# Two-layer conditioned trunk: feed-forward blocks around a retention and convolution mixer

A Trainium2 kernel in Tile, and a series of changes to it. Each change is traced through the code, then its result is given.

The kernel unrolls two layers in Python as a list of steps, each with the weight keys that it needs. `pump` loads weights ahead on nc.sync: wide ones land in three `raw` tiles and are split on ScalarE and VectorE into float32r hi and lo tiles, while ada blocks go straight into `s` slots. `three` multiplies hi·hi, hi·lo and lo·hi into one PSUM accumulation. `mods` and `mod_sample` write the modulated activations hh and hl for two halves of 288 columns, the last 64 being sample columns, and `retention` runs as a background generator advanced by `tick`. Tile derives the ordering from tile accesses, and the slots of the tags raw, hi, lo, s, t, lin and mis limit how far one step runs ahead of another.

## The inputs

The reference program's inputs, by name, type and shape:

~~~text
x_prompt: float32 [1, 512, 1024]
x_sample: float32 [8, 8, 1024]
c_prompt: float32 [1, 1024]
c_sample: float32 [8, 1024]
state_ret: float32 [2, 8, 8, 64, 128]
state_conf: float32 [2, 8, 30, 512]
state_sconv: float32 [2, 8, 2, 512]
w_ada: float32 [2, 1024, 9216]
b_ada: float32 [2, 9216]
g_ffn1: float32 [2, 1024]
w1_a: float32 [2, 1024, 2816]
w3_a: float32 [2, 1024, 2816]
w2_a: float32 [2, 2816, 1024]
g_mix: float32 [2, 1024]
w_in: float32 [2, 1024, 8704]
b_gate: float32 [2, 3072]
ret_gn_g: float32 [2, 1024]
w_ret_out: float32 [2, 1024, 1024]
conf_conv_w: float32 [2, 31, 512]
conf_conv_b: float32 [2, 512]
conf_ln_g: float32 [2, 512]
conf_ln_b: float32 [2, 512]
w_conf_out: float32 [2, 512, 1024]
sc_conv_w: float32 [2, 3, 512]
w_sc_out: float32 [2, 512, 1024]
w_o: float32 [2, 1024, 1024]
g_ffn2: float32 [2, 1024]
w1_b: float32 [2, 1024, 2816]
w3_b: float32 [2, 1024, 2816]
w2_b: float32 [2, 2816, 1024]
g_final: float32 [1024]
~~~

## The kernel

This version passes the check below. Parts that the changes do not touch are left out, as marked.

~~~python
from collections import deque
import numpy as np
import concourse.bass as bass
import concourse.tile as tile
from concourse import mybir
F32 = mybir.dt.float32
F32R = mybir.dt.float32r
I32 = mybir.dt.int32
AF = mybir.ActivationFunctionType
ALU = mybir.AluOpType
PSUM = bass.MemoryType.PSUM
L, D, S, NB, TS = 2, 1024, 512, 8, 8
H, DK, DV = 8, 64, 128
FT = 22
GROUPS = ((0, 6), (6, 8), (14, 8))
HB = 288
NT = 576
NP1 = S - HB
KC = 31
RAW, WB, AHEAD, ADA = 3, 5, 4, 12
POOLK = ((3, 6), (1, 3, 5, 7))
AT = 2
TAPS = 3, 2, 4
SLOTS, TEMPS = 38, 12
V_ADA, V_G1, V_GM, V_G2, V_BG, V_GN, V_CW, V_CB, V_LG, V_LB, V_SW = np.cumsum(
    [0, 72, 8, 8, 8, 24, 8, 124, 4, 4, 4]).tolist()
NV = V_SW + 12
# ... lines 28 to 30 left out
NC = C_ID + 128
T_Q, T_K, T_G, T_CA, T_CB, T_SB, T_SC, T_SX, T_GL = 0, 4, 8, 16, 20, 24, 28, 32, 36
def go(g, n):
    for _ in range(n):
        next(g, None)
def whole(g):
    while True:
        try:
            next(g)
        except StopIteration as e:
            return e.value
class Trunk:
    def __init__(self, nc, tc, d, o, ctx):
        self.nc, self.tc, self.d, self.o = nc, tc, d, o
        pool = lambda name, **k: ctx.enter_context(tc.tile_pool(name=name, **k))
# ... lines 46 to 48 left out
        self.tp = pool("temps", bufs=TEMPS)
        self.pp = pool("psum", bufs=1, space=PSUM)
        self.dp = pool("dram", bufs=1, space=bass.MemoryType.DRAM)
        self.n = 0
        self.steps = []
        self.spare = set()
        self.bg = deque()
        self.rate, self.taps = 1, 3
        self.later = []
        self.quota = 0
        self.ada_sb = None
    def name(self, s):
        self.n += 1
        return f"{s}{self.n}"
    def slot(self, shape, dt=F32, what="s"):
        return self.sp.tile(shape, dt, tag="s", name=self.name(what))
    def temp(self, shape, dt=F32, what="t"):
        return self.tp.tile(shape, dt, tag="t", name=self.name(what))
    def lin(self, n=512):
        return self.pp.tile([128, n], F32, tag="lin", bufs=5, name=self.name("pl"))
    def mis(self, n=512):
        return self.pp.tile([128, n], F32, tag="mis", bufs=3, name=self.name("pm"))
    def source(self, key):
        kind, l, *r = key
        a = self.d[kind][l]
        if kind in ("w2a", "w2b"):
            m, g = r
            f, n = GROUPS[g]
            return a[m][:, f * 128:(f + n) * 128], n * 128
        for i in r:
            a = a[i]
        return a, 1024
    def start(self):
        self.keys = [k for ks, _ in self.steps for k in ks]
        self.at = {k: i for i, k in enumerate(self.keys)}
        assert len(self.at) == len(self.keys)
        self.order = np.cumsum([k[0] not in ("ada", "do") for k in self.keys]).tolist()
        self.raw, self.late, self.split = deque(), deque(), {}
        self.n_dma = self.held = self.whole = self.live = self.cur = 0
    def rest(self):
        while self.late:
            lo, t, hi = self.late.popleft()
            self.nc.vector.tensor_sub(lo, t, hi.bitcast(F32))
    def pump(self, later=False):
        nc = self.nc
        while True:
            went = False
            if self.n_dma < len(self.keys) and self.keys[self.n_dma][0] == "do":
                getattr(self, self.keys[self.n_dma][1])()
                self.n_dma += 1
                went = True
            elif self.n_dma < len(self.keys) and self.keys[self.n_dma][0] == "ada":
                if self.whole < ADA and self.n_dma <= self.cur + 2 * ADA:
                    key = self.keys[self.n_dma]
                    self.split[key] = self.slot([128, 512], what="ada")
                    nc.sync.dma_start(self.split[key], self.source(key)[0])
                    self.n_dma += 1
                    self.whole += 1
                    went = True
            elif self.n_dma < len(self.keys) and self.held < RAW:
                src, n = self.source(self.keys[self.n_dma])
                t = self.wp.tile([128, 1024], F32, tag="raw", bufs=RAW, name=self.name("raw"))
                nc.sync.dma_start(t[:, :n], src)
                self.raw.append((self.n_dma, t, n))
                self.n_dma += 1
                self.held += 1
                went = True
            if self.raw and self.quota and self.order[self.raw[0][0]] <= self.order[self.cur] + AHEAD:
                key = self.keys[self.raw[0][0]]
                spare = key in self.spare
                if spare or self.live < WB:
                    _, t, n = self.raw.popleft()
                    self.quota -= 1
                    if spare:
                        w = [[self.slot([128, 512], F32R, "w") for _ in range(2)] for _ in range(2)]
                    else:
                        w = [[self.wp.tile([128, 1024], F32R, tag=x, bufs=WB, name=self.name(x))] for x in ("hi", "lo")]
                        self.live += 1
                    for i, (hi, lo) in enumerate(zip(*w)):
                        c = slice(512 * i, 512 * i + (512 if spare else n))
                        m = c.stop - c.start
                        nc.scalar.copy(hi[:, :m], t[:, c])
                        self.late.append((lo[:, :m], t[:, c], hi[:, :m]))
                    if not later:
                        self.rest()
                    self.split[key] = w
                    self.held -= 1
                    went = True
            if not went:
                return
    def use(self, key, later=False):
        self.cur = max(self.cur, self.at[key])
        self.pump(later)
        return self.split[key]
    def free(self, key):
        if key[0] == "ada":
            self.whole -= 1
        elif key not in self.spare:
            self.live -= 1
        del self.split[key]
    def tick(self):
        self.pump()
        self.ada_done()
        later, self.later = self.later, []
        for fn in later:
            fn()
        for _ in range(self.rate):
            if not self.bg:
                return
            try:
                next(self.bg[0])
            except StopIteration:
                self.bg.popleft()
    def drain(self):
        while self.bg:
            try:
                next(self.bg[0])
            except StopIteration:
                self.bg.popleft()
    def three(self, ps, w, kk, x, half, first, last):
        mm = self.nc.tensor.matmul
        i, at = divmod(kk, 8 // len(w[0]))
        hi, lo = w[0][i], w[1][i]
        c = slice(at * 128, (at + 1) * 128)
        t = slice(half * HB, (half + 1) * HB)
        mm(ps[:, :HB], hi[:, c], x[0][:, t], start=first, stop=False)
        mm(ps[:, :HB], hi[:, c], x[1][:, t], start=False, stop=False)
        mm(ps[:, :HB], lo[:, c], x[0][:, t], start=False, stop=last)
    def run(self, w, xs, half, k0=0, at=None, hook=None):
        ps = self.lin(HB)
        for i, x in enumerate(xs):
            self.three(ps, w, k0 + i, x, half, i == 0, i == len(xs) - 1)
            if i == at:
                hook()
        return ps
    def split_act(self, hi, lo, src, bias=None):
        nc = self.nc
        nc.scalar.copy(hi, src)
        nc.vector.tensor_sub(lo, src, hi.bitcast(F32))
    def setup(self):
        nc, cp, d = self.nc, self.cp, self.d
        self.cc = cp.tile([128, C_ID], F32, name="cc")
        self.vec = cp.tile([128, L * NV + 8], F32, name="vec")
        self.ones = cp.tile([128, 128], F32, name="ones")
        self.one512 = cp.tile([128, 128], F32, name="one512")
        self.cs = cp.tile([128, 8, 32], F32, name="cs")
        self.hh = cp.tile([128, 8, NT], F32R, name="hh")
        self.hl = cp.tile([128, 8, NT], F32R, name="hl")
        self.ada = [cp.tile([128, 72, 9], F32, name=f"ada{l}") for l in range(L)]
        self.h = [(self.hh[:, k], self.hl[:, k]) for k in range(8)]
        c = self.temp([128, 72])
        nc.sync.dma_start(c, d["c"])
        nc.gpsimd.memset(self.cs, 0.0)
        nc.gpsimd.memset(self.ones, 1.0)
        nc.gpsimd.memset(self.one512, 1.0 / 512)
# ... lines 204 to 209 left out
        self.ident = cp.tile([128, 128], F32, name="ident")
        nc.gpsimd.dma_start(self.vec, d["vec"])
        nc.gpsimd.dma_start(self.ident, d["const"][:, C_ID:C_ID + 128])
        nc.scalar.activation(self.cs[:, :, 0:9], c[:].rearrange("p (k n) -> p k n", n=9), AF.Silu)
    def more_x(self):
        self.nc.sync.dma_start(self.xs, self.d["xs"])
        for k in range(8):
            self.nc.sync.dma_start(self.x[k][:, HB:], self.d["x"][k][:, HB:])
    def v(self, l, at, n):
        return self.vec[:, l * NV + at:l * NV + at + n]
    def ada_unit(self, l, b, k):
        nc = self.nc
        if k == 0:
            self.ada_done()
            self.ps_ada = self.mis(256)
        for i in range(2):
            key = ("ada", l, b, k, i)
            w = self.use(key)
            c, r = k // 4, 2 * (k % 4) + i
            for j in range(4):
                nc.tensor.matmul(self.ps_ada[32 * j:32 * j + 32, 128 * c:128 * c + 128], self.cs[:, r],
                                 w[:, 128 * j:128 * j + 128], start=(r == 0), stop=(r == 7))
            self.free(key)
        if k == 7:
            self.ada_sb = l, b, self.temp([128, 256])
            nc.vector.tensor_copy(self.ada_sb[2], self.ps_ada)
    def ada_done(self):
        if not self.ada_sb:
            return
        nc = self.nc
        l, b, sb = self.ada_sb
        self.ada_sb = None
        pt = self.mis(256)
        for j in range(2):
            nc.tensor.transpose(pt[:, j * 128:(j + 1) * 128], sb[:, j * 128:(j + 1) * 128], self.ident)
        pv = pt[:].rearrange("p (h j r) -> p j h r", h=2, j=4)
        for s, k, i, n in (((SH1, 4 * b, 0, 4), (SC1, 4 * b, 4, 4)) if b < 2 else ((b, 0, 0, 8),)):
            at = 8 * s + k
            out = self.ada[l][:, at:at + n, :]
            bias = self.v(l, V_ADA + at, n)
            nc.vector.tensor_add(out.rearrange("p (j h) c -> p j h c", h=2), pv[:, i // 2:(i + n) // 2, :, 0:9],
                                 bias.rearrange("p (j h) -> p j h", h=2)[:, :, :, None]
                                 .broadcast_to([128, n // 2, 2, 9]))
            if s in (SC1, SC2, SC3):
                g = self.v(l, {SC1: V_G1, SC2: V_GM, SC3: V_G2}[s] + k, n)
                nc.vector.scalar_tensor_tensor(out, out, 1.0, g[:, :, None].broadcast_to([128, n, 9]),
                                               ALU.add, ALU.mult)
            elif s in (GT1, GT3):
                nc.vector.tensor_scalar_mul(out, out, 0.5)
    def rsqrt(self, v, n):
# ... lines 260 to 275 left out
        return y
    def stats(self, ssq, half, n, eps):
        nc = self.nc
        ps = self.mis(8)
        for j in range(3):
            a = half * HB + 96 * j
            nc.tensor.matmul(ps[:96, j:j + 1], ssq[:, a:a + 96], self.ones[:, 0:1], start=True, stop=True)
        yield
        v = self.temp([128, 3])
        nc.vector.tensor_scalar(v[:96], ps[:96, 0:3], 1.0 / n, eps, ALU.mult, ALU.add)
        yield
        y = yield from self.rsqrt(v[:96], 3)
        dg = self.temp([128, 3, 96])
        nc.vector.tensor_mul(dg[:96], self.ident[:96, None, 0:96].broadcast_to([96, 3, 96]),
                             y[:, :, None].broadcast_to([96, 3, 96]))
        return dg
    def spread(self, dg):
        ps = self.mis(HB)
        for j in range(3):
            self.nc.tensor.matmul(ps[:, 96 * j:96 * j + 96], self.ones[:96, :], dg[:96, j],
                                  start=True, stop=True)
        return ps
    def new_norm(self):
        self.ssq = self.slot([128, NT], what="ssq")
    def square(self, m, half, pool=False):
        nc = self.nc
        out = self.ssq[:, half * HB:(half + 1) * HB]
        to = out if m == 0 else self.temp([128, HB])[:]
        for a, b, x in ((0, HB, self.x[m][:, :HB]),) if half == 0 else (
                (0, NP1, self.x[m][:, HB:]), (NP1, HB, self.xs[:, m])):
            if pool:
                nc.gpsimd.tensor_mul(to[:, a:b], x, x)
            else:
                nc.scalar.activation(to[:, a:b], x, AF.Square)
        add = (nc.gpsimd if pool else nc.vector).tensor_add
        return (lambda: add(out, out, to)) if m else (lambda: None)
    def mods(self, l, sh, ps, half, early=False):
        nc = self.nc
        a = self.ada[l]
        n = HB if half == 0 else NP1
        c = slice(half * HB, half * HB + n)
        def halves(k, t):
            s = a[:, 8 * sh + k, 0:1]
            hi = self.hh[:, k, c]
            nc.scalar.activation(hi, t, AF.Identity, bias=s)
            if k not in POOLK[half]:
                nc.vector.scalar_tensor_tensor(self.hl[:, k, c], t, s, hi.bitcast(F32), ALU.add, ALU.subtract)
            else:
                z = self.temp([128, HB])[:, :n]
                nc.scalar.activation(z, t, AF.Identity, bias=s)
                nc.gpsimd.tensor_sub(self.hl[:, k, c], z, hi.bitcast(F32))
        before = None
        for k in range(8):
            t = self.temp([128, HB])[:, :n]
            g = a[:, 8 * (sh + 1) + k, 0:1]
            nc.vector.scalar_tensor_tensor(t, self.x[k][:, c], g, ps[:, :n], ALU.mult, ALU.mult)
            if before:
                halves(*before)
            before = k, t
            if k == 3 and early:
                halves(*before)
                before = None
            if k < 7:
                yield
        halves(*before)
        yield
    def mod_sample(self, l, sh, ps, k0=0, n=8):
        nc = self.nc
        a = self.ada[l]
        r = self.temp([128, 64])
        nc.scalar.copy(r, ps[:, NP1:HB])
        t = self.slot([128, n, 64])
        nc.gpsimd.tensor_mul(t, self.xs[:, k0:k0 + n], r[:, None, :].broadcast_to([128, n, 64]))
        tv = t[:].rearrange("p k (b t) -> p k b t", b=8)
        bc = lambda s: a[:, 8 * s + k0:8 * s + k0 + n, 1:9][:, :, :, None].broadcast_to([128, n, 8, 8])
        nc.gpsimd.tensor_mul(tv, tv, bc(sh + 1))
        nc.gpsimd.tensor_add(tv, tv, bc(sh))
        def finish():
            hi = self.hh[:, k0:k0 + n, S:]
            nc.scalar.copy(hi, t)
            nc.gpsimd.tensor_sub(self.hl[:, k0:k0 + n, S:], t, hi.bitcast(F32))
        return finish
    def end(self, keys, xs, post, last):
        ws = [self.use(k) for k in keys]
        for k, w in zip(keys, ws):
            post(k, 0, self.run(w, xs, 0))
        st = {}
        def stats():
            st["d"] = whole(self.stats(self.ssq, 0, D, 1e-6))
        def spread():
            st["g"] = last(self.spread(st["d"]))
            go(st["g"], 2)
        for i, (k, w) in enumerate(zip(keys, ws)):
            ps = self.run(w, xs, 1, 0, {0: 4, 1: 6}.get(i), {0: stats, 1: spread}.get(i))
            self.free(k)
            if i == 2:
                go(st["g"], 2)
            elif i == 3:
                go(st["g"], 1)
            add = post(k, 1, ps, False)
            if i == 0:
                self.pump(True)
            elif i < 3:
                go(st["g"], 1)
            add()
            if i == 3:
                go(st["g"], 1)
            self.rest()
    def outer(self, ws, half, hooks={}):
        ps = [self.lin(HB) for _ in ws]
        for k in range(8):
            for w, p in zip(ws, ps):
                self.three(p, w, k, self.h[k], half, k == 0, k == 7)
            if k in hooks:
                hooks[k]()
        return ps
    def begin(self, l, sh, pairs, post):
        st = {}
        def stats():
            st["d"] = whole(self.stats(self.ssq, 1, D, 1e-6))
        def spread():
            pr = self.spread(st["d"])
            st["s"] = self.mod_sample(l, sh, pr)
            st["g"] = self.mods(l, sh, pr, 1)
            go(st["g"], 2)
        more = lambda: go(st["g"], 2)
        ws = [self.use(k, True) for k in pairs[0]]
        ps = self.outer(ws, 0, {3: stats, 4: self.rest, 7: spread})
        more()
        post(pairs[0], 0, ps)
        st["s"]()
        ws = [self.use(k) for k in pairs[1]]
        ps = self.outer(ws, 0, {1: more, 3: more})
        post(pairs[1], 0, ps)
        for pair in pairs:
            ps = self.outer([self.use(k) for k in pair], 1)
            for k in pair:
                self.free(k)
            self.pump()
            post(pair, 1, ps)
    def row(self, dg):
        r = self.slot([128, HB])
        self.nc.scalar.copy(r, self.spread(dg))
        return r
    def first_unit(self, u):
        if u[2] == 0:
            self.new_norm()
            for k in range(8):
                self.square(k, 0)()
        elif u[2] == 7:
            self.adds = [self.square(k, 1) for k in range(8)]
        self.ada_unit(*u)
        if u[2] == 3:
            self.dg = whole(self.stats(self.ssq, 0, D, 1e-6))
        elif u[2] == 5:
            self.r0 = self.row(self.dg)
        elif u[2] == 7:
            for add in self.adds[:4]:
                add()
    def begin_first(self, l, sh, pair, post):
        st = {}
        def stats():
            st["d"] = yield from self.stats(self.ssq, 1, D, 1e-6)
        for add in self.adds[4:]:
            add()
        g0, s1 = self.mods(l, sh, self.r0, 0, True), stats()
        self.quota = 2
        ws = [self.use(k, True) for k in pair]
        self.ada_unit(0, 1, 0)
        for _ in range(4):
            go(s1, 4)
            go(g0, 1)
        self.rest()
        ps = [[self.lin(HB) for _ in ws] for _ in range(2)]
        def products(half, k0):
            for k in range(k0, k0 + 4):
                for w, p in zip(ws, ps[half]):
                    self.three(p, w, k, self.h[k], half, k == 0, k == 7)
        for k in range(1, 5):
            self.ada_unit(0, 1, k)
        r1 = self.row(st["d"])
        for k in range(5, 8):
            self.ada_unit(0, 1, k)
        finish = self.mod_sample(l, sh, r1, 0, 4)
        self.quota = 2
        self.pump(True)
        finish()
        g1 = self.mods(l, sh, r1, 1, True)
        go(g1, 4)
        self.rest()
        products(0, 0)
        self.ada_done()
        finish = self.mod_sample(l, sh, r1, 4, 4)
        go(g0, 4)
        products(1, 0)
        finish()
        go(g1, 4)
        self.quota = len(self.keys)
        for half in range(2):
            products(half, 4)
        for half in range(2):
            post(pair, half, ps[half])
        for k in pair:
            self.free(k)
    def residual(self, l, gate, final):
        def post(key, half, ps, now=True):
            nc = self.nc
            m = key[2]
            a = self.ada[l]
            g = a[:, 8 * gate + m, 0:1]
            if half == 0:
                x = self.x[m][:, :HB]
                nc.vector.scalar_tensor_tensor(x, ps[:, :HB], g, x, ALU.mult, ALU.add)
            else:
                x = self.x[m][:, HB:]
                nc.vector.scalar_tensor_tensor(x, ps[:, :NP1], g, x, ALU.mult, ALU.add)
                t = self.temp([128, 8, 8])
                gs = a[:, 8 * gate + m, 1:9]
                nc.vector.tensor_mul(t, ps[:, NP1:HB].rearrange("p (b t) -> p b t", b=8),
                                     gs[:, :, None].broadcast_to([128, 8, 8]))
                xs = self.xs[:, m]
                nc.gpsimd.tensor_add(xs, xs, t[:].rearrange("p b t -> p (b t)"))
            add = self.square(m, half, not now and m < 7) if final else lambda: None
            if now:
                add()
            return add
        return post
    def ffn(self, l, ab, sh, fill, first, last):
        w1, w3, w2 = "w1" + ab, "w3" + ab, "w2" + ab
        fill = deque(fill)
        g = {}
        def post(pair, half, ps):
            nc = self.nc
            f = pair[0][2]
            if half == 0:
                g[f] = (self.slot([128, NT], F32R, "ghi"), self.slot([128, NT], F32R, "glo"))
            c = slice(half * HB, (half + 1) * HB)
            s = self.temp([128, HB])
            nc.scalar.activation(s, ps[0][:, :HB], AF.Silu)
            nc.vector.tensor_mul(s, s, ps[1][:, :HB])
            self.split_act(g[f][0][:, c], g[f][1][:, c], s[:])
        def add_fill(n):
            for _ in range(min(n, len(fill))):
                u = fill.popleft()
                self.steps.append(([("ada", *u, i) for i in range(2)], lambda u=u: self.ada_unit(*u)))
# ... lines 521 to 523 left out
        def opening():
            if first:
                self.begin_first(l, sh, pairs[0], post)
            else:
                self.begin(l, sh, pairs[:2], post)
        def pair_step(pair):
            ws = [self.use(k) for k in pair]
            for half in range(2):
                ps = []
                for w, k in zip(ws, pair):
                    ps.append(self.run(w, self.h, half))
                    if half == 1:
                        self.free(k)
                    self.tick()
                post(pair, half, ps)
# ... lines 539 to 573 left out
    def mixer(self, l, last):
# ... lines 575 to 607 left out
        def qk_post(pair, half, ps):
            t = pair[0][2]
            rot((t % 4) // 2, "q" if t < 4 else "k", half, ps)
        def qk_keys(g):
            return [[win(T_Q + 2 * g), win(T_Q + 2 * g + 1)], [win(T_K + 2 * g), win(T_K + 2 * g + 1)]]
        def qk0():
            self.taps = TAPS[0]
            self.cos, self.sin = self.slot([128, NT]), self.slot([128, NT])
            nc.sync.dma_start(self.cos, d["cos"])
            nc.sync.dma_start(self.sin, d["sin"])
            self.begin(l, SH2, qk_keys(0), qk_post)
            self.xd = self.dp.tile([8, 128, S], F32, tag="xd", bufs=2, name=self.name("xd"))
            for k in range(8):
                nc.gpsimd.dma_start(self.xd[k], self.x[k])
            self.x = None
        def pair_step(pair, post):
            ws = [self.use(k) for k in pair]
            for half in range(2):
                ps = []
                for w, k in zip(ws, pair):
                    ps.append(self.run(w, self.h, half))
                    if half == 1:
                        self.free(k)
                    self.tick()
                post(pair, half, ps)
        def vstep(g, kp):
            if kp == 0:
                qkv[g, "ps"] = [self.lin() for _ in range(5)]
            key = ("v", l, g, kp)
            w = self.use(key)
            mm = self.nc.tensor.matmul
            for t in range(5):
                a = min(128 * t, NT - 128)
                ps = qkv[g, "ps"][t]
                for kk in range(2):
                    k = 2 * kp + kk
                    wh, wl = (x[0][:, kk * 512:(kk + 1) * 512] for x in w)
                    xh, xl = (x[:, a:a + 128] for x in self.h[k])
                    mm(ps, xh, wh, start=(k == 0), stop=False)
                    mm(ps, xh, wl, start=False, stop=False)
                    mm(ps, xl, wh, start=False, stop=(k == 7))
                if kp == 3:
                    v = self.slot([128, 512], what="v")
                    if t < 4:
                        nc.scalar.copy(v, ps)
                    else:
                        nc.scalar.copy(v[64:], ps[64:])
                        nc.scalar.copy(v[:64], ps[64:])
                    qkv.setdefault((g, "v"), []).append(v)
                if t in (1, 4):
                    self.tick()
            self.free(key)
            if kp == 3:
                self.bg.append(self.retention(l, g, qkv[g, "q"], qkv[g, "k"], qkv[g, "v"]))
                if g == 1:
                    qkv.clear()
                    self.cos = self.sin = None
# ... lines 665 to 670 left out
        for kp in range(4):
            st.append(([("v", l, 1, kp)], lambda kp=kp: vstep(1, kp)))
        pr = {}
        def short(i):
            nc = self.nc
            keys = [win(T_SC + i), win(T_SX + i), win(T_SB + i)]
            ws = [self.use(k) for k in keys]
            up = self.slot([128, S + 2], what="sup")
            us = self.temp([128, 8, 10], what="sus")
            sb = self.slot([128, NT], what="sb")
            nc.gpsimd.memset(up[:, 0:2], 0.0)
            nc.sync.dma_start(us[:, :, 0:2], d["sconv"][l, i])
# ... lines 683 to 751 left out
        def branch_steps(which, n, ms=range(8)):
            for m in ms:
                if which == "r":
                    keys = [("wro", l, m), win(T_GL + 8 * n + m)]
                else:
                    b = {"s": "wso", "c": "wco"}[which]
                    keys = ([(b, l, m // 2)] if m % 2 == 0 else []) + [win(T_GL + 8 * n + m)]
                st.append((keys, lambda m=m: branch(which, n, m)))
            if 7 in ms:
                st.append(([], lambda: pr.pop(which)))
# ... lines 762 to 905 left out
        def reload():
            self.x = []
            for k in range(8):
                t = self.slot([128, S], what="x")
                nc.gpsimd.dma_start(t, self.xd[k])
                self.x.append(t)
            self.new_norm()
# ... lines 913 to 930 left out
    def finish_retention(self):
        while 0 not in self.on or 1 not in self.on:
            try:
                next(self.bg[0])
            except StopIteration:
                self.bg.popleft()
    def retention(self, l, g, q, k, v):
# ... lines 938 to 941 left out
        s0, s0t = {}, {}
        def load(j):
            s0[j], s0t[j] = self.slot([128, 512], what="s0"), self.slot([128, 512], what="s0t")
            nc.sync.dma_start(s0[j], d["s0"][l, 4 * g + j])
            nc.sync.dma_start(s0t[j], d["s0t"][l, 4 * g + j])
# ... lines 947 to 959 left out
        mv = self.cp.tile([128, 18, 2], F32, tag="mv", bufs=2, name=self.name("mv"))
        def head_stats(on, n, at):
            for i in range(n):
                b = self.temp([128, 6])
                nc.vector.bn_stats(b, on[:, 128 * i:128 * i + 128])
                nc.vector.bn_aggr(mv[:, at + i], b)
        on = []
        state = None
        for c in range(4):
# ... lines 969 to 987 left out
            for par in range(2):
                pm = self.mis(256)
                for p in range(2):
# ... lines 991 to 993 left out
                    if c:
                        mm(pm[:, e], qd[p][rows(par), t], state[rows(par), e], start=False, stop=True)
                po.append(pm)
            pu = self.mis(256)
            for p in range(2):
                for par in range(2):
                    j = 2 * p + par
                    mm(pu[rows(par), 128 * p:128 * p + 128], kd[:, j], v[c][:, 128 * j:128 * j + 128],
                       start=True, stop=True)
            ot = self.slot([128, 512], what="on")
            for par in range(2):
                nc.scalar.copy(ot[:, 256 * par:256 * par + 256], po[par])
            new = self.temp([128, 256])
            if c == 0:
                nc.scalar.copy(new, pu)
            else:
                for p in range(2):
                    e = slice(128 * p, 128 * p + 128)
                    nc.vector.scalar_tensor_tensor(new[:, e], state[:, e],
                                                   cc[:, C_CD + 2 * g + p:C_CD + 2 * g + p + 1],
                                                   pu[:, e], ALU.mult, ALU.add)
            state = new
            head_stats(ot, 4, 4 * c)
            on.append(ot)
            if c == 3:
                load(0)
            yield
        for p in range(2):
            nc.gpsimd.dma_start(o["retp"][l, 4 * g + 2 * p:4 * g + 2 * p + 2].rearrange("h d e -> (h d) e"),
                                state[:, 128 * p:128 * p + 128])
        pk = self.mis(256)
        for p in range(2):
            nc.tensor.transpose(pk[:64, 128 * p:128 * p + 128], k[p][:, S:], self.ident)
        ps = self.mis(128)
        for p in range(2):
            for par in range(2):
                mm(ps[rows(par), 64 * p:64 * p + 64], k[p][rows(par), S:], q[p][rows(par), S:], start=True, stop=True)
        kd = self.temp([128, 4, 64])
        nc.vector.tensor_mul(kd[:64], pk[:64].rearrange("p (h d) -> p h d", h=4),
                             cc[:64, C_KDS + 4 * g:C_KDS + 4 * g + 4][:, :, None].broadcast_to([64, 4, 64]))
        sc = self.temp([128, 128])
        nc.vector.tensor_mul(sc, ps, cc[:, C_SMASK + 128 * g:C_SMASK + 128 * g + 128])
        yield
        po = self.mis(256)
        gam = lambda j: float((1.0 - 2.0 ** (-5.0 - (4 * g + j))) ** TS)
        for j in range(4):
            p, par = divmod(j, 2)
            if j < 3:
                load(j + 1)
            qe = self.temp([128, 4, 64])
            for b2 in range(2):
                bm = cc[rows(par), C_BM + 32 * b2:C_BM + 32 * b2 + 32].rearrange("p (k b) -> p k b", k=4)
                nc.gpsimd.tensor_mul(qe[rows(b2)].rearrange("p k (b t) -> p k b t", b=8),
                                     qd[p][rows(par), S:].rearrange("p (b t) -> p b t", b=8)[:, None]
                                     .broadcast_to([64, 4, 8, 8]),
                                     bm[:, :, :, None].broadcast_to([64, 4, 8, 8]))
            ke = self.slot([128, 8, 64], what="ke")
            nc.gpsimd.tensor_mul(ke[:64], kd[:64, j][:, None].broadcast_to([64, 8, 64]),
                                 cc[:64, C_BM2:C_BM2 + 8][:, :, None].broadcast_to([64, 8, 64]))
            yield
            e = slice(128 * p, 128 * p + 128)
            mm(po[rows(par), e], sc[rows(par), 64 * p:64 * p + 64], v[4][rows(par), 128 * j:128 * j + 128],
               start=True, stop=False)
            for kt in range(4):
                mm(po[rows(par), e], qe[:, kt], s0[j][:, 128 * kt:128 * kt + 128], start=False, stop=(kt == 3))
            pn = self.mis()
            mm(pn, v[4][:64, 128 * j:128 * j + 128], ke[:64].rearrange("p b d -> p (b d)"), start=True, stop=True)
            nc.vector.scalar_tensor_tensor(s0t[j], s0t[j], gam(j), pn, ALU.mult, ALU.add)
            nc.gpsimd.dma_start(o["rets"][l, 4 * g + j], s0t[j])
            del s0[j], s0t[j]
            yield
        ons = self.temp([128, 256])
        nc.scalar.copy(ons, po)
        head_stats(ons, 2, 16)
        vv = self.temp([128, 18])
        nc.vector.tensor_scalar_add(vv, mv[:, :, 1], 1e-5)
        r = whole(self.rsqrt(vv[:], 18))
        yield
        for c in range(5):
            t = on[c] if c < 4 else ons
            for i in range(4 if c < 4 else 2):
                a = t[:, 128 * i:128 * i + 128]
                n = 4 * c + i
                nc.vector.tensor_scalar(a, a, mv[:, n, 0:1], r[:, n:n + 1], ALU.subtract, ALU.mult)
            yield
        self.on[g] = (on, ons)
    def build(self):
        nc = self.nc
        def last(l, sh):
            return lambda pr: self.mods(l, sh, pr, 0)
        def consts():
            self.nc.gpsimd.dma_start(self.cc, self.d["const"][:, :C_ID])
        units = lambda l, b0: [(l, b, k) for b in range(b0, 9) for k in range(8)]
        for u in units(0, 0)[:8]:
            self.steps.append(([("ada", *u, i) for i in range(2)], lambda u=u: self.first_unit(u)))
        self.steps.append(([], self.ada_done))
        def final(pr, half=0):
            nc = self.nc
            n = HB if half == 0 else NP1
            c = slice(half * HB, half * HB + n)
            for k in range(8):
                g = self.vec[:, L * NV + k:L * NV + k + 1]
                t = self.slot([128, HB], what="y")
                nc.vector.scalar_tensor_tensor(t[:, :n], self.x[k][:, c], g, pr[:, :n], ALU.mult, ALU.mult)
                if half:
                    nc.vector.scalar_tensor_tensor(t[:, NP1:], self.xs[:, k], g, pr[:, NP1:], ALU.mult, ALU.mult)
                nc.sync.dma_start(self.o["y"][k][:, half * HB:(half + 1) * HB], t)
                yield
# ... lines 1102 to 1108 left out
        def closing():
            go(final(self.spread(whole(self.stats(self.ssq, 1, D, 1e-6))), 1), 8)
# ... lines 1111 to 1116 left out
def constants():
    c = np.zeros((128, NC), np.float32)
    lg = np.log(1.0 - 2.0 ** (-5.0 - np.arange(H)))
    i = np.arange(128)
    c[:, C_ID:C_ID + 128] = np.eye(128)
    dif = i[None, :] - i[:, None]
    dec = np.where(dif[None] >= 0, np.exp(np.maximum(dif, 0)[None] * lg[:, None, None]), 0.0)
    m = dec.reshape(2, 2, 2, 128, 128).transpose(3, 0, 2, 1, 4)
    c[:, C_MASK:C_MASK + 1024] = m.reshape(128, 1024)
    tok = np.arange(64)
    same = tok[:, None] // 8 == tok[None, :] // 8
    ds = tok[None, :] - tok[:, None]
    sm = np.where((ds >= 0)[None] & same[None], np.exp(np.maximum(ds, 0)[None] * lg[:, None, None]), 0.0)
    sm = sm.reshape(4, 2, 64, 64).transpose(1, 2, 0, 3)
    c[:, C_SMASK:C_SMASK + 256] = sm.reshape(128, 256)
    qt = np.exp((i + 1.0)[None, :] * lg[:, None])
    c[:, C_QT:C_QT + 512] = np.repeat(qt.reshape(4, 2, 1, 128).transpose(1, 2, 0, 3), 64, 1).reshape(128, 512)
    c[:, C_KD:C_KD + 8] = np.exp((127.0 - i)[:, None] * lg[None])
    c[:64, C_KDS:C_KDS + 8] = np.exp((7.0 - tok % 8)[:, None] * lg[None])
    c[:, C_CD:C_CD + 4] = np.repeat(np.exp(128 * lg).reshape(4, 2).T[:, None], 64, 1).reshape(128, 4)
    bm = np.zeros((2, 4, 8))
    for b in range(8):
        bm[b % 2, b // 2, b] = 1
    c[:, C_BM:C_BM + 64] = bm.reshape(1, 64)
    c[:64, C_BM2:C_BM2 + 8] = tok[:, None] // 8 == np.arange(8)[None]
    pos = np.concatenate([np.arange(S), np.tile(4096 + np.arange(TS), NB)]).astype(np.float32)
    fr = (10000.0 ** (-np.arange(32) / 32)).astype(np.float32)
    ang = (pos[None, :] * fr[:, None]).astype(np.float64)
    cos = np.tile(np.cos(ang), (4, 1)).astype(np.float32)
    sin = np.tile(np.sin(ang), (4, 1)).astype(np.float32)
    return c, cos, sin
def layouts(a):
    C = np.ascontiguousarray
# ... lines 1150 to 1152 left out
    wide = lambda w: C(w.reshape(L, 4, 2, 128, w.shape[2] // 512, 512).transpose(0, 4, 1, 3, 2, 5)
                       .reshape(L, w.shape[2] // 512, 4, 128, 1024))
    pairs = lambda w: C(w.reshape(L, 4, 128, 4, 2, 128).transpose(0, 3, 2, 4, 1, 5).reshape(L, 4, 128, 1024))
    halves = lambda w: w.reshape(L, D, 2, 4, 2, 32).transpose(0, 1, 2, 4, 3, 5).reshape(L, D, 512)
    win = a["w_in"]
# ... lines 1158 to 1163 left out
        vt(a["b_ada"], 72), vt(a["g_ffn1"], 8), vt(a["g_mix"], 8), vt(a["g_ffn2"], 8), vt(a["b_gate"], 24),
        vt(a["ret_gn_g"], 8),
        a["conf_conv_w"].reshape(L, KC, 4, 128).transpose(0, 3, 2, 1).reshape(L, 128, 124),
        vt(a["conf_conv_b"], 4), vt(a["conf_ln_g"], 4), vt(a["conf_ln_b"], 4),
        a["sc_conv_w"].reshape(L, 3, 4, 128).transpose(0, 3, 2, 1).reshape(L, 128, 12)], 2)
    d["vec"] = C(np.concatenate([vec[0], vec[1], a["g_final"].reshape(8, 128).T], 1))
    d["const"], d["cos"], d["sin"] = constants()
    wa = a["w_ada"].reshape(L, D, 18, 512)
    wa = np.concatenate([wa[:, :, [0, 2, 1, 3]], wa[:, :, 4:]], 2)
    d["ada"] = C(wa.reshape(L, 8, 128, 9, 4, 2, 128).transpose(0, 3, 5, 1, 2, 4, 6).reshape(L, 9, 8, 2, 128, 512))
    d["w1a"], d["w3a"], d["w2a"] = blocks(a["w1_a"]), blocks(a["w3_a"]), blocks(a["w2_a"])
    d["w1b"], d["w3b"], d["w2b"] = blocks(a["w1_b"]), blocks(a["w3_b"]), blocks(a["w2_b"])
    d["win"] = blocks(np.concatenate([halves(win[..., 0:512]), halves(win[..., 512:1024]), win[..., 2048:]], 2))
    d["v"] = wide(win[..., 1024:2048])
    d["wro"], d["wo"] = blocks(a["w_ret_out"]), blocks(a["w_o"])
    d["wco"], d["wso"] = pairs(a["w_conf_out"]), pairs(a["w_sc_out"])
    sr = a["state_ret"]
    d["s0"] = C(sr.reshape(L, 4, 2, H, DK, DV).transpose(0, 3, 2, 4, 1, 5).reshape(L, H, 128, 512))
    d["s0t"] = C(sr.transpose(0, 2, 4, 1, 3).reshape(L, H, DV, NB * DK))
    d["conf"] = C(a["state_conf"].reshape(L, NB, KC - 1, 4, 128).transpose(0, 3, 4, 1, 2))
    d["sconv"] = C(a["state_sconv"].reshape(L, NB, 2, 4, 128).transpose(0, 3, 4, 1, 2))
    return d
OUTS = {
    "y": (8, 128, NT), "retp": (L, H, DK, DV), "rets": (L, H, DV, NB * DK), "cfp": (L, 4, 128, KC - 1),
    "cfs": (L, 4, 128, NB, KC - 1), "scp": (L, 4, 128, 2), "scs": (L, 4, 128, NB, 2),
}
def program(shapes):
    from contextlib import ExitStack
    import concourse.bacc as bacc
    nc = bacc.Bacc("TRN2", target_bir_lowering=False, num_devices=1)
    d = {n: nc.dram_tensor(f"in_{n}", list(s), F32, kind="ExternalInput").ap() for n, s in shapes.items()}
    o = {n: nc.dram_tensor(f"out_{n}", list(s), F32, kind="ExternalOutput").ap() for n, s in OUTS.items()}
    with tile.TileContext(nc) as tc, ExitStack() as ctx:
        Trunk(nc, tc, d, o, ctx).build()
    return nc
def kernel(**inputs):
# ... lines 1200 to 1204 left out
    C = np.ascontiguousarray
# ... lines 1206 to 1216 left out
~~~

## The check

Each version is built for the chip and then run in the instruction-level simulator with its race detector on. The run must end, and the outputs must be finite and agree with the reference within bounds. A version can fail by a data race (a PSUM bank conflict among them), a semaphore race, a deadlock, NaN or inf, wrong values, a read of memory that it has not written, or a refusal by the build. The simulator fills memory that was never written with NaN and refuses most reads of bytes that still belong to an earlier tile. Tile gives a tile its slot at its first write; tiles of one tag take their slots in the order in which the code first writes them, while other ready work may be reordered; a deadlock over slots is found when the kernel is built.

## Change 1, to the kernel above

~~~diff
--- before.py
+++ after.py
@@ -414,7 +414,7 @@
             self.pump()
             post(pair, 1, ps)
     def row(self, dg):
-        r = self.slot([128, HB])
+        r = self.temp([128, HB])
         self.nc.scalar.copy(r, self.spread(dg))
         return r
     def first_unit(self, u):
@@ -462,7 +462,6 @@
         finish()
         g1 = self.mods(l, sh, r1, 1, True)
         go(g1, 4)
-        self.rest()
         products(0, 0)
         self.ada_done()
         finish = self.mod_sample(l, sh, r1, 4, 4)
~~~

The change allocates the tile returned by row from the temps pool instead of the slot pool, and drops the self.rest() call that stood before products(0, 0) in begin_first. Two things are to be checked: whether every lo tile queued in self.late is written before three reads it, and whether the TEMPS buffers can hold self.r0 and r1 until their last reads in mods and mod_sample.

The `self.pump(True)` of begin_first, with `self.quota = 2` above it, copies hi for two raw tiles, queues their `tensor_sub` calls in self.late and lowers `held` at once. A further raw load is traced while all RAW = 3 slots belong to tiles that still have a reader to come. With `self.rest()` gone, those subtractions are traced in a later step's pump, after all of begin_first. That pump runs before `three` reads these lo tiles, so the values are safe; the slots are not.

Behind the waiting load, nc.sync carries add_fill's ada loads into tag `s`. The second mod_sample's `t` is an `s` tile and is first written after them. `finish()` holds ScalarE at `nc.scalar.copy(hi, t)`, the last `go(g1, 4)` has its activations behind that copy, and its hl writes on VectorE need their results. `self.tc.manual_schedule()` in `build` keeps both engines in their written order, so the subtractions behind those writes never run and no raw slot comes free.

TEMPS = 12 is not short: r0, r1, the `ada_sb` tile, r, two t and a z make seven.

Verdict: it deadlocks.

Result: the version deadlocked.

~~~text
DeadlockException: Deadlock detected!
Tile raw103_486 (needed by I-487, InstDMACopy from kernel.py::111) is waiting for a slot of tag 'raw' of pool 'weights' (bufs=3); all of that tag's slots are held by raw89_407, raw90_409, raw95_435.
If the tiles on a line above must be live at the same time, raise bufs= for their tag or give some of them another tag.
  line 1201, in kernel: nc = program({n: v.shape for n, v in d.items()})
  line 1195, in program: with tile.TileContext(nc) as tc, ExitStack() as ctx:
~~~

## Change 2, to the kernel above

~~~diff
--- before.py
+++ after.py
@@ -55,7 +55,7 @@
         self.bg = deque()
         self.rate, self.taps = 1, 3
         self.later = []
-        self.quota = 0
+        self.hold = True
         self.ada_sb = None
     def name(self, s):
         self.n += 1
@@ -113,12 +113,11 @@
                 self.n_dma += 1
                 self.held += 1
                 went = True
-            if self.raw and self.quota and self.order[self.raw[0][0]] <= self.order[self.cur] + AHEAD:
+            if self.raw and not self.hold and self.order[self.raw[0][0]] <= self.order[self.cur] + AHEAD:
                 key = self.keys[self.raw[0][0]]
                 spare = key in self.spare
                 if spare or self.live < WB:
                     _, t, n = self.raw.popleft()
-                    self.quota -= 1
                     if spare:
                         w = [[self.slot([128, 512], F32R, "w") for _ in range(2)] for _ in range(2)]
                     else:
@@ -222,13 +221,12 @@
         if k == 0:
             self.ada_done()
             self.ps_ada = self.mis(256)
-        for i in range(2):
-            key = ("ada", l, b, k, i)
-            w = self.use(key)
-            c, r = k // 4, 2 * (k % 4) + i
-            for j in range(4):
-                nc.tensor.matmul(self.ps_ada[32 * j:32 * j + 32, 128 * c:128 * c + 128], self.cs[:, r],
-                                 w[:, 128 * j:128 * j + 128], start=(r == 0), stop=(r == 7))
+        keys = [("ada", l, b, k, i) for i in range(2)]
+        ws = [self.use(key) for key in keys]
+        for j in range(4):
+            w = ws[j // 2][:, 256 * (j % 2):256 * (j % 2) + 256]
+            nc.tensor.matmul(self.ps_ada[32 * j:32 * j + 32, :], self.cs[:, k], w, start=(k == 0), stop=(k == 7))
+        for key in keys:
             self.free(key)
         if k == 7:
             self.ada_sb = l, b, self.temp([128, 256])
@@ -414,7 +412,7 @@
             self.pump()
             post(pair, 1, ps)
     def row(self, dg):
-        r = self.slot([128, HB])
+        r = self.temp([128, HB])
         self.nc.scalar.copy(r, self.spread(dg))
         return r
     def first_unit(self, u):
@@ -439,9 +437,9 @@
         for add in self.adds[4:]:
             add()
         g0, s1 = self.mods(l, sh, self.r0, 0, True), stats()
-        self.quota = 2
+        self.hold = False
         ws = [self.use(k, True) for k in pair]
-        self.ada_unit(0, 1, 0)
+        self.hold = True
         for _ in range(4):
             go(s1, 4)
             go(g0, 1)
@@ -451,26 +449,23 @@
             for k in range(k0, k0 + 4):
                 for w, p in zip(ws, ps[half]):
                     self.three(p, w, k, self.h[k], half, k == 0, k == 7)
-        for k in range(1, 5):
+        for k in range(4):
             self.ada_unit(0, 1, k)
         r1 = self.row(st["d"])
-        for k in range(5, 8):
+        for k in range(4, 8):
             self.ada_unit(0, 1, k)
         finish = self.mod_sample(l, sh, r1, 0, 4)
-        self.quota = 2
-        self.pump(True)
-        finish()
         g1 = self.mods(l, sh, r1, 1, True)
         go(g1, 4)
-        self.rest()
+        finish()
         products(0, 0)
         self.ada_done()
+        self.hold = False
         finish = self.mod_sample(l, sh, r1, 4, 4)
         go(g0, 4)
         products(1, 0)
+        go(g1, 4)
         finish()
-        go(g1, 4)
-        self.quota = len(self.keys)
         for half in range(2):
             products(half, 4)
         for half in range(2):
~~~

The change replaces quota with hold, moves row to temps, reorders begin_first, and rewrites ada_unit to issue four 256-column matmuls per unit against self.cs[:, k]. Two things are to be checked: whether the blocks of d["ada"] hold the rows and columns that ada_unit multiplies by self.cs[:, k], and whether self.pump fills self.split for every ada key used while self.hold is true.

The line that fills d["ada"] is untouched. Its `transpose(0, 3, 5, 1, 2, 4, 6)` puts the column half h ahead of the row chunk, and the last reshape folds 8*h + chunk into 2*k + i. Block i of unit k therefore holds row chunk 2*(k % 4) + i and, for each of four groups, the 128 columns of half k // 4. The new ada_unit multiplies both blocks by `self.cs[:, k]`. Unit 1 pairs chunk 1 of cs with weight chunks 2 and 3, and of 16 blocks only (0, 0) and (7, 1) meet their own chunk. The 256-column slices also join two 128-column groups that belong to different j. ps_ada holds wrong sums, ada_done spreads them into self.ada, and every `mods` and `residual` reads that.

Of pump's tests, only the one for conversion reads `self.hold`. The ada branch asks for `self.whole < ADA`, 12, and the bound on n_dma, and each unit frees both of its keys. self.split is filled, so the kernel builds, ends and delivers finite but wrong outputs.

Verdict: it gives wrong values.

Result: the version gave wrong values.

~~~text
output 0 (1, 512, 1024): relative error 1.211e+00 (under 2e-2 is asked for); farthest at (0, 387, 802): -4.610018730163574 for 4.714778423309326
output 1 (8, 8, 1024): relative error 1.194e+00 (under 2e-2 is asked for); farthest at (7, 3, 756): -4.5931901931762695 for 6.128565311431885
output 2 (2, 1, 8, 64, 128): relative error 1.285e+00 (under 2e-2 is asked for); farthest at (1, 0, 7, 26, 45): -631.9278564453125 for 17.950265884399414
output 3 (2, 8, 8, 64, 128): relative error 1.036e+00 (under 2e-2 is asked for); farthest at (1, 6, 6, 57, 25): 28.92760467529297 for 1.7034448385238647
output 4 (2, 1, 30, 512): relative error 9.324e-01 (under 2e-2 is asked for); farthest at (1, 0, 26, 171): 1.2414116859436035 for -2.185452699661255
[cut]
~~~

## Change 3, to the kernel above

~~~diff
--- before.py
+++ after.py
@@ -55,7 +55,7 @@
         self.bg = deque()
         self.rate, self.taps = 1, 3
         self.later = []
-        self.quota = 0
+        self.hold = True
         self.ada_sb = None
     def name(self, s):
         self.n += 1
@@ -113,12 +113,11 @@
                 self.n_dma += 1
                 self.held += 1
                 went = True
-            if self.raw and self.quota and self.order[self.raw[0][0]] <= self.order[self.cur] + AHEAD:
+            if self.raw and not self.hold and self.order[self.raw[0][0]] <= self.order[self.cur] + AHEAD:
                 key = self.keys[self.raw[0][0]]
                 spare = key in self.spare
                 if spare or self.live < WB:
                     _, t, n = self.raw.popleft()
-                    self.quota -= 1
                     if spare:
                         w = [[self.slot([128, 512], F32R, "w") for _ in range(2)] for _ in range(2)]
                     else:
@@ -414,7 +413,7 @@
             self.pump()
             post(pair, 1, ps)
     def row(self, dg):
-        r = self.slot([128, HB])
+        r = self.temp([128, HB])
         self.nc.scalar.copy(r, self.spread(dg))
         return r
     def first_unit(self, u):
@@ -439,9 +438,9 @@
         for add in self.adds[4:]:
             add()
         g0, s1 = self.mods(l, sh, self.r0, 0, True), stats()
-        self.quota = 2
+        self.hold = False
         ws = [self.use(k, True) for k in pair]
-        self.ada_unit(0, 1, 0)
+        self.hold = True
         for _ in range(4):
             go(s1, 4)
             go(g0, 1)
@@ -451,26 +450,25 @@
             for k in range(k0, k0 + 4):
                 for w, p in zip(ws, ps[half]):
                     self.three(p, w, k, self.h[k], half, k == 0, k == 7)
-        for k in range(1, 5):
+        for k in range(2):
             self.ada_unit(0, 1, k)
         r1 = self.row(st["d"])
-        for k in range(5, 8):
-            self.ada_unit(0, 1, k)
         finish = self.mod_sample(l, sh, r1, 0, 4)
-        self.quota = 2
-        self.pump(True)
-        finish()
         g1 = self.mods(l, sh, r1, 1, True)
         go(g1, 4)
-        self.rest()
+        finish()
         products(0, 0)
+        for k in range(2, 6):
+            self.ada_unit(0, 1, k)
+        products(1, 0)
+        for k in range(6, 8):
+            self.ada_unit(0, 1, k)
         self.ada_done()
+        self.hold = False
         finish = self.mod_sample(l, sh, r1, 4, 4)
         go(g0, 4)
-        products(1, 0)
+        go(g1, 4)
         finish()
-        go(g1, 4)
-        self.quota = len(self.keys)
         for half in range(2):
             products(half, 4)
         for half in range(2):
@@ -1017,6 +1015,7 @@
             on.append(ot)
             if c == 3:
                 load(0)
+                load(1)
             yield
         for p in range(2):
             nc.gpsimd.dma_start(o["retp"][l, 4 * g + 2 * p:4 * g + 2 * p + 2].rearrange("h d e -> (h d) e"),
~~~

The change replaces quota with hold, moves row to temps, interleaves the ada_unit calls with products in begin_first, and adds load(1) after load(0) in retention. Two things are to be checked: whether the SLOTS buffers suffice when s0[1] and s0t[1] are loaded at both places, and whether hh and hl hold rows 0 to 3, sample columns included, before products(1, 0) reads them.

`load(1)` at `c == 3` fills two `s` slots that nothing reads. At j == 0 `load(j + 1)` binds s0[1] and s0t[1] to new tiles with the same source, and head 1 reads those. The only accessor of a dropped tile is its own DMA, so its slot waits for no later line. It can delay another of the SLOTS = 38 but closes no circle.

`go(g1, 4)` with early set runs halves(0) to halves(3), columns 288 to 511. The finish of `mod_sample(l, sh, r1, 0, 4)` writes columns 512 to 575 of the same rows. Both are traced above products(0, 0), hence above products(1, 0), which reads 288 to 575.

While hold is true nothing is converted, so raw loads stop at held == RAW. Between the pair's `use(k, True)` and `self.rest()` the code takes slots of no tag but mis and t, and writes hh and hl, so the queued subtractions are reached and free their raw slots. After `self.hold = False` the next pump is not a later one and subtracts each tile that it converts before it traces another raw load. Rows 4 to 7 follow ada_done.

Verdict: it passes the check.

Result: the version passed the check.

## Change 4, to the kernel above

~~~diff
--- before.py
+++ after.py
@@ -414,7 +414,7 @@
             self.pump()
             post(pair, 1, ps)
     def row(self, dg):
-        r = self.slot([128, HB])
+        r = self.temp([128, HB])
         self.nc.scalar.copy(r, self.spread(dg))
         return r
     def first_unit(self, u):
@@ -462,7 +462,6 @@
         finish()
         g1 = self.mods(l, sh, r1, 1, True)
         go(g1, 4)
-        self.rest()
         products(0, 0)
         self.ada_done()
         finish = self.mod_sample(l, sh, r1, 4, 4)
@@ -470,6 +469,7 @@
         products(1, 0)
         finish()
         go(g1, 4)
+        self.rest()
         self.quota = len(self.keys)
         for half in range(2):
             products(half, 4)
~~~

The change allocates the tile returned by row from temps, and moves the second self.rest() in begin_first from before products(0, 0) to after the last go(g1, 4). Two things are to be checked: whether raw tiles still queued in self.late keep their slots until the moved self.rest() reads them, and whether the TEMPS buffers can hold self.r0 and r1 through begin_first.

The `self.pump(True)` of begin_first, with `self.quota = 2` above it, converts two of three raw tiles: the hi copy is traced, the `tensor_sub` is queued, and `self.held -= 1` lets another raw load be traced. A raw tile keeps its slot until its last reader, so the contents are safe. All RAW = 3 slots therefore stay taken until the moved `self.rest()`, and the new load waits for it.

pump goes on to add_fill's ada keys, which nc.sync loads into tag `s`. `self.tc.manual_schedule()` in `build` keeps nc.sync in its written order, so these loads stand behind the raw load. `t` of `mod_sample(l, sh, r1, 4, 4)` is an `s` tile first written after them. The second finish() copies that t on ScalarE; the activations of the last `go(g1, 4)` queue behind the copy. VectorE's hl writes wait for those activations, and the subtractions of `self.rest()` stand behind the hl writes. They alone would free a raw slot, so the circle is closed.

Temps are not short: r0, r1, the `ada_sb` tile, r, two t and a z take seven of TEMPS = 12.

Verdict: it deadlocks.

Result: the version deadlocked.

~~~text
DeadlockException: Deadlock detected!
Tile raw103_486 (needed by I-487, InstDMACopy from kernel.py::111) is waiting for a slot of tag 'raw' of pool 'weights' (bufs=3); all of that tag's slots are held by raw89_407, raw90_409, raw95_435.
If the tiles on a line above must be live at the same time, raise bufs= for their tag or give some of them another tag.
  line 1202, in kernel: nc = program({n: v.shape for n, v in d.items()})
  line 1196, in program: with tile.TileContext(nc) as tc, ExitStack() as ctx:
~~~

## Change 5, to the kernel above

~~~diff
--- before.py
+++ after.py
@@ -400,13 +400,14 @@
             go(st["g"], 2)
         more = lambda: go(st["g"], 2)
         ws = [self.use(k, True) for k in pairs[0]]
-        ps = self.outer(ws, 0, {3: stats, 4: self.rest, 7: spread})
-        more()
-        post(pairs[0], 0, ps)
-        st["s"]()
-        ws = [self.use(k) for k in pairs[1]]
-        ps = self.outer(ws, 0, {1: more, 3: more})
-        post(pairs[1], 0, ps)
+        ps = self.outer(ws, 0, {3: stats, 4: self.rest})
+        ws = [self.use(k, True) for k in pairs[1]]
+        def first():
+            more()
+            st["s"]()
+            self.rest()
+            post(pairs[0], 0, ps)
+        post(pairs[1], 0, self.outer(ws, 0, {0: spread, 1: first, 3: more, 5: more}))
         for pair in pairs:
             ps = self.outer([self.use(k) for k in pair], 1)
             for k in pair:
~~~

The change moves spread, the remaining mods steps, the mod_sample finish and the first pair's post in begin into hooks of the second pair's outer call. Two things are to be checked: whether the lo tiles of pairs[1] are written before outer reads them at k == 0, and whether all of half 1 of hh and hl is written before the half-1 outer calls.

`use(k, True)` on pairs[0] lets pump convert up to AHEAD = 4 keys past cur, within WB = 5 live weights. The four weights of both pairs fit in that. Those of their subtractions that are still queued are traced by `self.rest` at k == 4 of the first outer call, so the lo tiles of pairs[1] are written before the second outer reads them at k == 0. The four lin tiles then live fit its five buffers.

mods needs eight steps. `spread` takes two and leaves row 0 written, first's `more()` adds rows 1 and 2, the hook at 3 rows 3 and 4, the hook at 5 rows 5 to 7. `st["s"]()` writes columns 512 to 575 of all eight rows. All of it is traced before the half-1 outer calls.

`use(k, True)` on pairs[1] may queue further subtractions while a raw load waits. In `first` they follow `more()` on VectorE, whose inputs are pr, x, self.ada and ScalarE activations traced ahead of the finish's copy. None needs mod_sample's t, so the subtractions run and the raw slots come free.

Verdict: it passes the check.

Result: the version passed the check.

## Change 6, on top of change 5

~~~diff
--- before.py
+++ after.py
@@ -222,13 +222,12 @@
         if k == 0:
             self.ada_done()
             self.ps_ada = self.mis(256)
-        for i in range(2):
-            key = ("ada", l, b, k, i)
-            w = self.use(key)
-            c, r = k // 4, 2 * (k % 4) + i
-            for j in range(4):
-                nc.tensor.matmul(self.ps_ada[32 * j:32 * j + 32, 128 * c:128 * c + 128], self.cs[:, r],
-                                 w[:, 128 * j:128 * j + 128], start=(r == 0), stop=(r == 7))
+        keys = [("ada", l, b, k, i) for i in range(2)]
+        ws = [self.use(key) for key in keys]
+        for j in range(4):
+            w = ws[j // 2][:, 256 * (j % 2):256 * (j % 2) + 256]
+            nc.tensor.matmul(self.ps_ada[32 * j:32 * j + 32, :], self.cs[:, k], w, start=(k == 0), stop=(k == 7))
+        for key in keys:
             self.free(key)
         if k == 7:
             self.ada_sb = l, b, self.temp([128, 256])
@@ -344,7 +343,7 @@
         a = self.ada[l]
         r = self.temp([128, 64])
         nc.scalar.copy(r, ps[:, NP1:HB])
-        t = self.slot([128, n, 64])
+        t = (self.slot if n > 4 else self.temp)([128, n, 64])
         nc.gpsimd.tensor_mul(t, self.xs[:, k0:k0 + n], r[:, None, :].broadcast_to([128, n, 64]))
         tv = t[:].rearrange("p k (b t) -> p k b t", b=8)
         bc = lambda s: a[:, 8 * s + k0:8 * s + k0 + n, 1:9][:, :, :, None].broadcast_to([128, n, 8, 8])
@@ -394,9 +393,9 @@
         def stats():
             st["d"] = whole(self.stats(self.ssq, 1, D, 1e-6))
         def spread():
-            pr = self.spread(st["d"])
-            st["s"] = self.mod_sample(l, sh, pr)
-            st["g"] = self.mods(l, sh, pr, 1)
+            r = self.spread(st["d"])
+            st["s"] = self.mod_sample(l, sh, r)
+            st["g"] = self.mods(l, sh, r, 1)
             go(st["g"], 2)
         more = lambda: go(st["g"], 2)
         ws = [self.use(k, True) for k in pairs[0]]
@@ -1018,6 +1017,7 @@
             on.append(ot)
             if c == 3:
                 load(0)
+                load(1)
             yield
         for p in range(2):
             nc.gpsimd.dma_start(o["retp"][l, 4 * g + 2 * p:4 * g + 2 * p + 2].rearrange("h d e -> (h d) e"),
@@ -1037,31 +1037,42 @@
         yield
         po = self.mis(256)
         gam = lambda j: float((1.0 - 2.0 ** (-5.0 - (4 * g + j))) ** TS)
-        for j in range(4):
-            p, par = divmod(j, 2)
-            if j < 3:
-                load(j + 1)
-            qe = self.temp([128, 4, 64])
-            for b2 in range(2):
-                bm = cc[rows(par), C_BM + 32 * b2:C_BM + 32 * b2 + 32].rearrange("p (k b) -> p k b", k=4)
-                nc.gpsimd.tensor_mul(qe[rows(b2)].rearrange("p k (b t) -> p k b t", b=8),
-                                     qd[p][rows(par), S:].rearrange("p (b t) -> p b t", b=8)[:, None]
-                                     .broadcast_to([64, 4, 8, 8]),
-                                     bm[:, :, :, None].broadcast_to([64, 4, 8, 8]))
+        for p in range(2):
+            qe = []
             ke = self.slot([128, 8, 64], what="ke")
-            nc.gpsimd.tensor_mul(ke[:64], kd[:64, j][:, None].broadcast_to([64, 8, 64]),
-                                 cc[:64, C_BM2:C_BM2 + 8][:, :, None].broadcast_to([64, 8, 64]))
+            for par in range(2):
+                qe.append(self.temp([128, 4, 64]))
+                for b2 in range(2):
+                    bm = cc[rows(par), C_BM + 32 * b2:C_BM + 32 * b2 + 32].rearrange("p (k b) -> p k b", k=4)
+                    nc.gpsimd.tensor_mul(qe[par][rows(b2)].rearrange("p k (b t) -> p k b t", b=8),
+                                         qd[p][rows(par), S:].rearrange("p (b t) -> p b t", b=8)[:, None]
+                                         .broadcast_to([64, 4, 8, 8]),
+                                         bm[:, :, :, None].broadcast_to([64, 4, 8, 8]))
+                nc.gpsimd.tensor_mul(ke[rows(par)], kd[:64, 2 * p + par][:, None].broadcast_to([64, 8, 64]),
+                                     cc[:64, C_BM2:C_BM2 + 8][:, :, None].broadcast_to([64, 8, 64]))
+                yield
             yield
             e = slice(128 * p, 128 * p + 128)
-            mm(po[rows(par), e], sc[rows(par), 64 * p:64 * p + 64], v[4][rows(par), 128 * j:128 * j + 128],
-               start=True, stop=False)
+            head = lambda par: slice(128 * (2 * p + par), 128 * (2 * p + par) + 128)
+            for par in range(2):
+                mm(po[rows(par), e], sc[rows(par), 64 * p:64 * p + 64], v[4][rows(par), head(par)],
+                   start=True, stop=False)
             for kt in range(4):
-                mm(po[rows(par), e], qe[:, kt], s0[j][:, 128 * kt:128 * kt + 128], start=False, stop=(kt == 3))
-            pn = self.mis()
-            mm(pn, v[4][:64, 128 * j:128 * j + 128], ke[:64].rearrange("p b d -> p (b d)"), start=True, stop=True)
-            nc.vector.scalar_tensor_tensor(s0t[j], s0t[j], gam(j), pn, ALU.mult, ALU.add)
-            nc.gpsimd.dma_start(o["rets"][l, 4 * g + j], s0t[j])
-            del s0[j], s0t[j]
+                for par in range(2):
+                    mm(po[rows(par), e], qe[par][:, kt], s0[2 * p + par][:, 128 * kt:128 * kt + 128],
+                       start=False, stop=(kt == 3))
+            pn = [self.mis() for _ in range(2)]
+            for par in range(2):
+                mm(pn[par], v[4][rows(par), head(par)], ke[rows(par)].rearrange("p b d -> p (b d)"),
+                   start=True, stop=True)
+            for par in range(2):
+                j = 2 * p + par
+                nc.vector.scalar_tensor_tensor(s0t[j], s0t[j], gam(j), pn[par], ALU.mult, ALU.add)
+                nc.gpsimd.dma_start(o["rets"][l, 4 * g + j], s0t[j])
+                del s0[j], s0t[j]
+            if p == 0:
+                load(2)
+                load(3)
             yield
         ons = self.temp([128, 256])
         nc.scalar.copy(ons, po)
@@ -1171,7 +1182,7 @@
     d["const"], d["cos"], d["sin"] = constants()
     wa = a["w_ada"].reshape(L, D, 18, 512)
     wa = np.concatenate([wa[:, :, [0, 2, 1, 3]], wa[:, :, 4:]], 2)
-    d["ada"] = C(wa.reshape(L, 8, 128, 9, 4, 2, 128).transpose(0, 3, 5, 1, 2, 4, 6).reshape(L, 9, 8, 2, 128, 512))
+    d["ada"] = C(wa.reshape(L, 8, 128, 9, 2, 512).transpose(0, 3, 1, 4, 2, 5))
     d["w1a"], d["w3a"], d["w2a"] = blocks(a["w1_a"]), blocks(a["w3_a"]), blocks(a["w2_a"])
     d["w1b"], d["w3b"], d["w2b"] = blocks(a["w1_b"]), blocks(a["w3_b"]), blocks(a["w2_b"])
     d["win"] = blocks(np.concatenate([halves(win[..., 0:512]), halves(win[..., 512:1024]), win[..., 2048:]], 2))
~~~

The change makes ada_unit issue 256-column matmuls with a new d["ada"] layout, puts four-row mod_sample tiles in temps, and has retention process sample heads in pairs. Two things are to be checked: whether po and both pn tiles fit the three mis buffers beside other live mis tiles, and whether each half of ke, v[4] and qe carries its own head's data.

po lives from its first matmul to the copy into ons, which leaves two of three mis buffers, and pn[0] and pn[1] take them. The scalar_tensor_tensor that reads each needs only its own matmul and a load traced earlier, so the buffers come free.

v[4] holds the 64 sample tokens in both partition halves, by its two copies from `ps[64:]`. ke[rows(par)] is built from kd[:64, 2 * p + par], and qe[par] from qd[p][rows(par), S:], so each half meets head(par) and s0[2 * p + par]. The two po groups lie in different quadrants, whose written-bits the Trainium skill (PSUM — Partial Sum Buffer) treats as independent. Heads 0 and 1 are loaded at `c == 3`, heads 2 and 3 after p == 0.

The new d["ada"] puts row chunk k and columns 512*i in block (k, i). Group j takes `ws[j // 2]` from column 256*(j % 2), which is columns 256*j of chunk k, the rows of `self.cs[:, k]`.

Verdict: it passes the check.

Result: the version passed the check.

## Change 7, on top of change 6

~~~diff
--- before.py
+++ after.py
@@ -393,20 +393,24 @@
         def stats():
             st["d"] = whole(self.stats(self.ssq, 1, D, 1e-6))
         def spread():
-            r = self.spread(st["d"])
-            st["s"] = self.mod_sample(l, sh, r)
-            st["g"] = self.mods(l, sh, r, 1)
+            st["r"] = self.spread(st["d"])
+            st["s"] = self.mod_sample(l, sh, st["r"], 0, 4)
+            st["g"] = self.mods(l, sh, st["r"], 1)
             go(st["g"], 2)
         more = lambda: go(st["g"], 2)
         ws = [self.use(k, True) for k in pairs[0]]
         ps = self.outer(ws, 0, {3: stats, 4: self.rest})
         ws = [self.use(k, True) for k in pairs[1]]
         def first():
+            st["s"]()
+            st["s"] = self.mod_sample(l, sh, st["r"], 4, 4)
+            more()
+            self.rest()
+            post(pairs[0], 0, ps)
+        def second():
             more()
             st["s"]()
-            self.rest()
-            post(pairs[0], 0, ps)
-        post(pairs[1], 0, self.outer(ws, 0, {0: spread, 1: first, 3: more, 5: more}))
+        post(pairs[1], 0, self.outer(ws, 0, {0: spread, 1: first, 3: second, 5: more}))
         for pair in pairs:
             ps = self.outer([self.use(k) for k in pair], 1)
             for k in pair:
~~~

The change splits begin's single eight-row mod_sample call into two four-row calls, started in spread and first and finished in first and second. Two things are to be checked: whether the TEMPS buffers suffice for the four-row tiles beside the temps of mods and post, and whether both finishes write the sample columns of all eight rows of hh and hl before half 1 reads them.

From spread to the end of `more()` in first, the code first-writes nine temps: r, t and two mods tiles in spread, then r and t of the second mod_sample, then t, z and t for steps three and four. Nine fit TEMPS = 12 even if none is freed, and each has its readers traced by the next hooks. The four-row t is a temp because `n > 4` is false.

That also decides the raw slots. `use(k, True)` on pairs[1] can leave a raw load waiting on nc.sync with ada loads for tag `s` behind it. Neither t is an `s` tile, so `st["s"]()` does not wait for them. Its ScalarE copy runs, the activations of `more()` follow, VectorE writes hl row 2, and the subtractions of `self.rest()` free the raw slots.

first calls the finish for rows 0 to 3, then rebinds `st["s"]` to the finish for rows 4 to 7, which second calls at k == 3. Both write columns 512 to 575. The mods steps run 2 + 2 + 2 + 2 = 8, so all rows are complete before half 1 is read.

Verdict: it passes the check.

Result: the version passed the check.
